# A change to a kernel

A Trainium2 kernel in Tile. Each change is traced through the code before it is run; then its result is given, and at the end why.

## The inputs

From the reference program:

~~~python
D_MODEL = 1024
BATCH = 1
SEQ = 512
DEPTH = 2
GRID_W = 64
CTX_LEN = 256
N_Q_HEADS = 8
N_KV_HEADS = 2
GQA_GROUP = N_Q_HEADS // N_KV_HEADS
HEAD_DIM = 128
ATTN_WIDTH = N_Q_HEADS * HEAD_DIM
KV_WIDTH = N_KV_HEADS * HEAD_DIM
ROPE_THETA = 10000.0
ROPE_FREQS = HEAD_DIM // 4
Q_BLOCK = 128
ATTN_SCALE = 1.0 / math.sqrt(HEAD_DIM)
GMLP_WIDTH = D_MODEL
GMLP_GROUPS = 4
GMLP_GROUP_DIM = GMLP_WIDTH // GMLP_GROUPS
CHUNK = 128
CONV_WIDTH = D_MODEL
CONV_KERNEL = 31
CONV_PAD = CONV_KERNEL // 2
N_BRANCHES = 3
D_FF = 4 * D_MODEL
EPS = 1e-6
Q_OFF = 0
K_OFF = Q_OFF + ATTN_WIDTH
V_OFF = K_OFF + KV_WIDTH
GU_OFF = V_OFF + KV_WIDTH
GV_OFF = GU_OFF + GMLP_WIDTH
CG_OFF = GV_OFF + GMLP_WIDTH
GATE_OFF = CG_OFF + 2 * CONV_WIDTH
IN_COLS = GATE_OFF + N_BRANCHES * D_MODEL
DEPTH_2 = 1
HEAD_DIM_2 = 64
GDN_HEADS = 6
GDN_CONV = 4
GDN_CHUNK = 64
GDN_WIDTH = GDN_HEADS * HEAD_DIM_2
NSA_HEADS = 6
NSA_KV_HEADS = 2
NSA_GROUP = NSA_HEADS // NSA_KV_HEADS
CMP_LEN = 32
WINDOW = 512
def setup_inputs(seed=0):
    out = dict(first_inputs(seed))
    for name, value in second_inputs(seed + 1).items():
        if name != "x":
            out[name + "_2"] = value
    return out
def setup_inputs(seed=0):
    import zlib
    import numpy as np
    out = dict(_drawn_inputs(seed))
    spreads = {}
    factors = {'ctx': 4.208,
     'q_norm_g': 8.0,
     'k_norm_g': 8.0,
     'conv_b': 7.147,
     'conv_norm_b': 8.0,
     'norm_mix_2': 5.479,
     'gdn_norm_2': 8.0,
     'nsa_q_norm_2': 8.0,
     'nsa_k_norm_2': 8.0,
     'cmp_pos_2': 6.276,
     'norm_ffn_2': 4.411}
    for name, (base, spread) in spreads.items():
        noise = np.random.default_rng([zlib.crc32(name.encode()), seed]).standard_normal(out[name].shape)
        drawn = base * np.exp(spread * noise) if base else spread * noise
        out[name] = __import__('jax').numpy.asarray(drawn.astype(out[name].dtype))
    for name, factor in factors.items():
        out[name] = (out[name] * factor).astype(out[name].dtype)
    return out
~~~

## The kernel

This version passes the check below. Parts that the changes do not touch are left out, as marked.

~~~python
import math
from contextlib import ExitStack
import numpy as np
import concourse.bass as bass
import concourse.tile as tile
from concourse import mybir
F32 = mybir.dt.float32
F32R = mybir.dt.float32r
AF = mybir.ActivationFunctionType
ALU = mybir.AluOpType
AX = mybir.AxisListType.X
PSUM = bass.MemoryType.PSUM
DRAM = bass.MemoryType.DRAM
P = 128
D = 1024
KT = 8
S = 512
NCTX = 256
EPS = 1e-6
CW = 256
Q0, K0, V0, GU0, GV0, CG0, CG1, GA0, GG0, GC0 = (
    0, 1024, 1280, 1536, 2560, 3584, 4608, 5632, 6656, 7680)
PC_MIXPRE, PC_MIXPOST, PC_FFPRE, PC_FFPOST, PC_CB, PC_CNG, PC_CNB, PC_GN = range(0, 64, 8)
# ... lines 24 to 29 left out
class FM:
    def __init__(self, b, n, T, dt, name, new=None):
        self.b, self.n, self.T, self.dt, self.name = b, n, T, dt, name
        self.new = new or b.t
        self.per = S // T
        self.tiles = {}
    def k(self, i):
        t = i // self.per
        if t not in self.tiles:
            self.tiles[t] = self.new(f"{self.name}{t}", self.dt)
        o = (i % self.per) * self.T
        return self.tiles[t][:, o:o + self.T]
class Cols:
    def __init__(self, fm, c0, c1):
        self.fm, self.c0, self.c1, self.T = fm, c0, c1, c1 - c0
    def k(self, i):
        return self.fm.k(i)[:, self.c0:self.c1]
class Tiles:
    def __init__(self, tiles):
        self.tiles, self.T = tiles, S
    def k(self, i):
        return self.tiles[i]
HALVES = ((0, 256), (256, 512))
NB = {"n": 5, "e": 2, "wr": 4, "wh": 4, "wl": 4, "gl": 3, "sm": 32, "t": 51}
class Parts:
    def __init__(self, b, n, T, dt, name, new=None):
        self.T = T
        self.parts = [FM(b, n, 256, dt, f"{name}{i}", new) for i in range(T // 256)]
    def cut(self, c0, c1):
        return [(self.parts[a // 256], a, a + 256) for a in range(c0, c1, 256)]
class Stream:
    def __init__(self, name, T, ctx):
        self.name, self.T, self.nt, self.ctx = name, T, T // P, ctx
        self.halves = HALVES if T == S else ((0, T),)
def advance(g, n=1):
    for _ in range(n):
# ... lines 66 to 68 left out
def interleave(a, b, na, nb):
    la = lb = True
    while la or lb:
        la = la and advance(a, na)
        lb = lb and advance(b, nb)
class Builder:
    def __init__(self, es, tc, I):
# ... lines 76 to 81 stand in the diff
        self.sp = ent(tc.tile_pool(name="sp", bufs=4))
        self.tp = ent(tc.tile_pool(name="tp", bufs=NB["t"]))
        self.dp = ent(tc.tile_pool(name="dp", bufs=1, space=DRAM))
        self.bg = []
        self.bg_rate = 0.0
        self.bg_acc = 0.0
        self.in_bg = False
    def nm(self, name):
        self.uid += 1
        return f"{name}_{self.uid}"
    def fy(self, name, dt=F32):
        return self.xp.tile([P, S], dt, tag="fy", bufs=self.nfy, name=self.nm(name))
    def t(self, name, dt=F32):
        return self.tp.tile([P, S], dt, tag="t", name=self.nm(name))
    def n(self, name, T=S, dt=F32):
        return self.sp.tile([P, S], dt, tag="n", bufs=NB["n"], name=self.nm(name))[:, 0:T]
    def e(self, name, T=S, dt=F32):
        return self.sp.tile([P, S], dt, tag="e", bufs=NB["e"], name=self.nm(name))[:, 0:T]
    def psum(self, name="g"):
        return self.ps.tile([P, 512], F32, tag="g", bufs=4, name=self.nm(name))
    def psum2(self, name="s"):
        if self.ps_y:
            return self.ps.tile([P, 512], F32, tag="y", bufs=4, name=self.nm(name))
        return self.ps.tile([P, 1024], F32, tag="s2", bufs=2, name=self.nm(name))
    def small(self, n, name="sm"):
        return self.sp.tile([P, 24], F32, tag="sm", bufs=NB["sm"], name=self.nm(name))[:, 0:n]
    def tick(self, w=1.0):
        if self.in_bg:
            return
        self.bg_acc += self.bg_rate * w
        while self.bg and self.bg_acc >= 1.0:
            self.bg_acc -= 1.0
            self.run_bg()
    def run_bg(self):
        self.in_bg = True
        self.bg.pop(0)()
        self.in_bg = False
    def flush_bg(self):
        while self.bg:
            self.run_bg()
        self.bg_acc = 0.0
    def keeping(self, load, passes=2, num=KT):
        kept = {}
        def run(number):
            n = NB["wh"] if number < passes - 1 else 0
            ks = list(range(num))[::-1] if number % 2 else list(range(num))
            for i, k in enumerate(ks):
                W = kept.pop(k, None)
                if W is None:
                    W = load(k)
                if i >= num - n:
                    kept[k] = W
# ... lines 134 to 141 stand in the diff
        lo = self.wp.tile([P, KT * P], F32R, tag="wl", bufs=NB["wl"], name=self.nm("wl"))[:, 0:n]
        nc.scalar.copy(hi, raw)
# ... lines 144 to 149 stand in the diff
        raw = self.wp.tile([P, KT * P], F32, tag="wr", bufs=NB["wr"], name=self.nm("wr"))
        nc.sync.dma_start(raw, ap)
        for u in range(2):
            hi, lo = self.t("wth", F32R), self.t("wtl", F32R)
            self.split(raw[:, u * S:(u + 1) * S], hi, lo)
            r += [[w[:, k * P:(k + 1) * P] for w in (hi, lo)] for k in range(4)]
        return r
    def mm3(self, ps, a, b, start, stop):
        mm = self.nc.tensor.matmul
        mm(ps, a[0], b[0], start=start, stop=False)
        mm(ps, a[0], b[1], start=False, stop=False)
        mm(ps, a[1], b[0], start=False, stop=stop)
    def gemm(self, ps, W, act, n=P, ks=range(KT), first=0, last=KT - 1):
# ... lines 163 to 172 stand in the diff
        for k in range(KT):
            self.mm3(ps, [x.k(k)[:, j * P:(j + 1) * P] for x in act], W[k], k == 0, k == KT - 1)
    def split(self, src, hi, lo):
        self.nc.scalar.copy(hi, src)
        self.nc.vector.tensor_sub(lo, src, hi.bitcast(F32))
    def colsum(self, acc, T, ps=None):
        ps = self.psum2("cs") if ps is None else ps
        for j in range(T // P):
            self.nc.tensor.matmul(ps[:, j:j + 1], acc[:, j * P:(j + 1) * P], self.ones, start=True, stop=True)
        return ps[:, :T // P]
    def rsqrt(self, ss, n, scale, post=None, rows=P):
        nc = self.nc
        v = self.small(n)[0:rows]
        nc.vector.tensor_scalar(v, ss, scale, EPS, op0=ALU.mult, op1=ALU.add)
        r = self.small(n)[0:rows]
        nc.gpsimd.tensor_tensor(r, v, self.mhalf[0:rows].to_broadcast([rows, n]), ALU.pow)
        if post is not None:
            r2 = self.small(n)[0:rows]
            nc.vector.tensor_scalar(r2, r, post, None, op0=ALU.mult)
            return r2
        return r
    def bcast(self, col, T, ps=None):
        ps = self.psum2("bc") if ps is None else ps
        for j in range(T // P):
            self.nc.tensor.transpose(ps[:, j * P:(j + 1) * P],
                                     col[:, j:j + 1].to_broadcast([P, P]), self.ident)
        return ps[:, :T]
    def add_sq(self, acc, src, k, tile, eng=None):
        nc = self.nc
        if k == 0:
            nc.scalar.activation(acc, src, AF.Square)
        else:
            sq = tile("sq", acc.shape[1])
            nc.scalar.activation(sq, src, AF.Square)
            (eng or nc.gpsimd).tensor_tensor(acc, acc, sq, ALU.add)
    def row_scale(self, acc, T):
        return self.rsqrt(self.colsum(acc, T), T // P, 1.0 / D)
    def norm_apply(self, x, T, bc, A, B, hi, lo, ks=range(KT)):
        nc = self.nc
        for k in ks:
            u = self.n("u", T)
            nc.vector.tensor_mul(u, x.k(k), bc)
            f = self.n("f", T)
            if B is None:
                nc.scalar.activation(hi.k(k), u, AF.Copy, scale=A[:, k:k + 1])
                nc.gpsimd.tensor_scalar(f, u, A[:, k:k + 1], 1.0, op0=ALU.mult, op1=ALU.mult)
            else:
                nc.scalar.activation(hi.k(k), u, AF.Identity, scale=A[:, k:k + 1], bias=B[:, k:k + 1])
                nc.gpsimd.tensor_scalar(f, u, A[:, k:k + 1], B[:, k:k + 1], op0=ALU.mult, op1=ALU.add)
            nc.vector.tensor_tensor(lo.k(k), f, hi.k(k).bitcast(F32), ALU.subtract)
    def new_act(self, T, name, n=KT):
        return [FM(self, n, T, F32R, name + "h"), FM(self, n, T, F32R, name + "l")]
    def load_x(self, dram, T, name):
        x = FM(self, KT, T, F32, name)
        per = S // T
        for k in range(0, KT, per):
            x.k(k)
            self.nc.sync.dma_start(x.tiles[k // per], dram[:, k * T:(k + per) * T])
        return x
    def load_half(self, x, dram, i):
        T = dram.shape[1] // KT
        src = dram.rearrange("p (k t) -> p k t", t=T)
        for k in range(0, KT, 2):
            x.k(k)
            self.nc.sync.dma_start(x.tiles[k // 2].rearrange("p (k t) -> p k t", t=256),
                                   src[:, k:k + 2, i * 256:i * 256 + 256])
    def store_half(self, x, dram, i):
        T = dram.shape[1] // KT
        dst = dram.rearrange("p (k t) -> p k t", t=T)
        for k, t in x.tiles.items():
            self.nc.sync.dma_start(dst[:, 2 * k:2 * k + 2, i * 256:i * 256 + 256],
                                   t.rearrange("p (k t) -> p k t", t=256))
    def store_x(self, x, dram):
        for i, t in x.tiles.items():
            self.nc.sync.dma_start(dram[:, i * S:(i + 1) * S], t)
    def setup(self):
        nc, I = self.nc, self.I
# ... lines 250 to 258 left out
    def setup_layers(self, pool):
        nc, I = self.nc, self.I
# ... lines 261 to 263 left out
        sc = pool.tile([P, 2 * KT], F32, name="scc")
        nc.scalar.activation(sc, self.cc, AF.Silu)
        self.st = pool.tile([P, KT, 32], F32, name="adast")
# ... lines 267 to 269 left out
        for l in range(2):
# ... lines 271 to 273 left out
            self.mod.append(pool.tile([P, 12, 2, 4], F32, name=f"mod{l}"))
    def setup_rope(self):
        nc, I, pool = self.nc, self.I, self.lp
# ... lines 277 to 281 left out
        nc, I, pool = self.nc, self.I, self.xp
# ... lines 283 to 289 left out
    def ada_jobs(self, l, c0, c1):
        nc = self.nc
        jobs = []
# ... lines 293 to 296 left out
            raw = self.wp.tile([P, KT * P], F32, tag="wr", bufs=NB["wr"], name=self.nm("wr"))
# ... lines 298 to 307 left out
        def end(c):
# ... lines 309 to 318 left out
            del v[c]
        for c in range(c0, c1):
            for g in range(4):
                jobs.append(lambda c=c, g=g: chunk(c, g))
                if g == 1 and c > c0:
                    jobs.append(lambda c=c: end(c - 1))
            jobs.append(lambda c=c: row(c))
        return jobs + [lambda: None, lambda: end(c1 - 1)]
    def vec(self, l, i, s):
        return self.mod[l][:, 2 * i:2 * i + 2, s, :]
    def fold(self, l, s, i, pc, plus_one, name):
        nc = self.nc
        r = self.lp.tile([P, KT], F32, tag=f"fold{s}_{i}", bufs=2, name=self.nm(name))
        g = self.pcol[l][:, pc:pc + KT].rearrange("p (a b) -> p a b", b=4)
        nc.vector.scalar_tensor_tensor(r.rearrange("p (a b) -> p a b", b=4), self.vec(l, i, s),
                                       1.0 if plus_one else 0.0, g, op0=ALU.add, op1=ALU.mult)
        return r
    def shift(self, l, s, i, name):
        r = self.lp.tile([P, KT], F32, tag=f"shift{s}_{i}", bufs=2, name=self.nm(name))
# ... lines 338 to 346 stand in the diff
        nc.scalar.activation(a, ps, AF.Copy, scale=g)
        r = self.n("rr", T)
        nc.scalar.activation(r[0:64], ps[64:128], AF.Copy, scale=g[64:128])
        nc.scalar.activation(r[64:128], ps[0:64], AF.Copy, scale=g[0:64])
        nc.vector.tensor_mul(a, a, self.cos[:, t0:t0 + T])
# ... lines 352 to 390 stand in the diff
        W = len(kvs) * 256
        nk = W // P
        vt = [[v.k(j) for v in V] for (K, V) in kvs for j in range(2)]
        qs, work = {}, {}
        def project(hd, part):
            if part == 0:
                qs[hd] = [self.psum("q")[:, :T], self.win(l, Q0 + hd * P)]
                self.gemm(*qs[hd], h, ks=range(0, 4))
                return
            ps, w = qs[hd]
            self.gemm(ps, w, h, ks=range(4, 8))
            sq = self.n("hsq", T)
            nc.scalar.activation(sq, ps, AF.Square)
            if st.ctx:
                a = self.n("qa", T)
                nc.scalar.activation(a, ps, AF.Copy, scale=g)
            else:
                a = self.rope(ps, T, 0, g)
            q = [self.t("qh", F32R)[:, :T], self.t("ql", F32R)[:, :T]]
            self.split(a, *q)
            qs[hd] = [q, sq]
        def stats(hd):
            q, sq = qs[hd]
            ss = self.colsum(sq, T, self.psum("cs"))
            qs[hd] = [q, self.rsqrt(ss, st.nt, 1.0 / P, post=1.0 / math.sqrt(P))]
# ... lines 416 to 448 left out
        def values(hd, qp):
            PT = work.pop((hd, qp))
            kv = hd // 4
# ... lines 452 to 461 left out
        for t in range(first, n + lv):
# ... lines 463 to 465 left out
            if nqp == 2:
                if 0 <= hd < 8:
                    project(hd, part)
                if part == 0 and 0 <= hd - 1 < 8:
                    stats(hd - 1)
            else:
                if 0 <= hd < 8:
                    project(hd, 0)
                    project(hd, 1)
                if 0 <= hd - 1 < 8:
                    stats(hd - 1)
            if 0 <= t - lv < n:
                values(*units[t - lv])
            if 0 <= t - lt < n:
# ... lines 480 to 485 stand in the diff
        for k in range(n):
            self.split(x.k(k), r[0].k(k), r[1].k(k))
        return r
    def branch(self, st, l, h, act, wname, gate0, merged, ahead, out=None):
        nc, T = self.nc, st.T
        sg = FM(self, KT, T, F32, "sg")
        def gate(k):
            pg = self.psum("pg")[:, :T]
            self.gemm(pg, self.win(l, gate0 + k * P), h)
            nc.scalar.activation(sg.k(k), pg, AF.Sigmoid)
            self.tick()
        for k in range(ahead):
            gate(k)
# ... lines 499 to 505 stand in the diff
                nc.vector.tensor_mul(sg.k(k), pb, sg.k(k))
                nc.gpsimd.tensor_tensor(merged.k(k), merged.k(k), sg.k(k), ALU.add)
            if out:
                self.split(merged.k(k), out[0].k(k), out[1].k(k))
            self.tick()
            if k + ahead < KT:
                gate(k + ahead)
    def gmlp(self, st, l, h):
        nc, T = self.nc, st.T
        gv = [[self.t("gv") for _ in range(2)] for _ in range(st.nt)]
        ss = [self.small(4) for _ in range(st.nt)]
        for c in range(4):
            W = self.win_tok(l, GV0 + c * CW)
            for j in range(st.nt):
                ps = self.psum("gv")[:, :CW]
                self.gemm_tok(ps, W, h, j)
                o = (c % 2) * CW
                dst = gv[j][c // 2][:, o:o + CW]
                nc.scalar.activation(dst, ps, AF.Gelu_apprx_tanh)
                junk = self.e("junk", CW)
                nc.scalar.activation(junk, dst, AF.Square, accum_out=ss[j][:, c:c + 1])
                self.tick(0.5)
        for j in range(st.nt):
            s1 = self.small(1)
            nc.vector.tensor_reduce(s1, ss[j], AX, ALU.add)
            rs = self.rsqrt(s1, 1, 1.0 / D)
# ... lines 532 to 534 left out
        pend = None
# ... lines 536 to 549 left out
        for k in range(KT):
# ... lines 551 to 556 left out
            pend = (k, u)
        finish(*pend)
        return act
    def conv_jobs(self, st, l, h, Y):
        nc, T = self.nc, st.T
        pc = self.pcol[l]
        jobs = []
# ... lines 564 to 594 left out
    def conv_act_jobs(self, st, l, Y, act):
        nc, T = self.nc, st.T
# ... lines 597 to 606 left out
            nc.vector.tensor_scalar(mu, self.colsum(v["ss"], T), 1.0 / D, None, op0=ALU.mult)
            v["mu"] = mu
        def square():
            bc = self.bcast(v["mu"], T)
# ... lines 611 to 615 left out
        def scale():
            v["rs"] = self.row_scale(v["acc"], T)
        def bcast():
            v["bc"] = self.bcast(v["rs"], T)
        def apply(k):
            nc.vector.tensor_mul(Y.k(k), Y.k(k), v["bc"])
# ... lines 622 to 630 left out
    def acc(self, T, name="acc"):
        return self.sp.tile([P, 256], F32, tag="acc", bufs=4, name=self.nm(name))[:, 0:T]
    def norm_jobs(self, x, T, rs, A, B, hv):
        v = {}
        def step(k):
            if k == 0:
                v["bc"] = self.bcast(rs() if callable(rs) else rs, T)
            self.norm_apply(x, T, v["bc"], A, B, *hv, ks=(k,))
        return [lambda k=k: step(k) for k in range(KT)]
    def chain_jobs(self, y, T, acc, G, x, A, B, hv, done=None):
        nc = self.nc
        v = {}
        def a():
            v["r"] = self.row_scale(acc(), T)
        def b():
            bc = self.bcast(v["r"], T)
            v["acc"] = self.acc(T, "xacc")
            for k in range(KT):
                u = self.n("ru", T)
                nc.vector.tensor_mul(u, y.k(k), bc)
                nc.vector.scalar_tensor_tensor(x.k(k), u, G[:, k:k + 1], x.k(k), op0=ALU.mult, op1=ALU.add)
                self.add_sq(v["acc"], x.k(k), k, self.n, nc.vector if k == KT - 1 else None)
        def c():
            v["r"] = self.row_scale(v["acc"], T)
        def d():
            self.norm_apply(x, T, self.bcast(v["r"], T), A, B, *hv)
            if done:
                done()
        nop = lambda: None
        return [a, b, nop, nop, nop, c, d]
    def spread(self, jobs, units):
# ... lines 662 to 674 stand in the diff
            self.spread(conv, 45.0)
            merged = FM(self, KT, T, F32, "m" + st.name)
            act = self.new_act(T, "os")
            for k in range(KT):
                self.split(O.k(k), act[0].k(k), act[1].k(k))
            del O
            self.branch(st, l, h, lambda: act, "w_attn_o", GA0, merged, 4)
            self.setup_gmlp(l)
            act = self.gmlp(st, l, h)
            self.branch(st, l, h, lambda: act, "w_gmlp_o", GG0, merged, 2)
            self.flush_bg()
        act = self.new_act(T, "c")
        self.spread(self.conv_act_jobs(st, l, Y, act), None)
        self.run_bg()
        out = self.new_act(T, "m" + st.name)
        def rest():
            self.spread(jobs(), 7.0 if st.ctx else None)
            return act
        self.branch(st, l, h, rest, "w_conv_o", GC0, merged, KT, out)
        self.flush_bg()
        return out
    def ff(self, sts, hs, w1, w2, pre, tail, after, jobs=()):
# ... lines 697 to 707 left out
        def up(k, W, si, c0, c1):
            T, q, k = c1 - c0, k // KT, k % KT
            ps = self.psum("f1")[:, :T]
            self.gemm(ps, W, [Cols(x, c0, c1) for x in hs[si]])
            r = self.e("relu", T)
            nc.scalar.activation(r, ps, AF.Relu)
            cut = (lambda x: [(x, c0, c1)]) if q < 3 else (lambda x: x.cut(c0, c1))
            parts = list(zip(*(cut(x) for x in hidden(q)[si])))
            for (hi, a, b), _ in parts:
                o = slice(a, b) if q < 3 else slice(0, 256)
                nc.scalar.activation(hi.k(k)[:, o], r[:, a - c0:b - c0], AF.Square)
            nc.gpsimd.tensor_tensor(r, r, r, ALU.mult)
            for (hi, a, b), (lo, _, _) in parts:
                o = slice(a, b) if q < 3 else slice(0, 256)
                nc.vector.tensor_tensor(lo.k(k)[:, o], r[:, a - c0:b - c0], hi.k(k)[:, o].bitcast(F32), ALU.subtract)
        def down(q, hid, k, W, si, c0, c1, acc=None, first=False):
            T = c1 - c0
            ps = self.psum("f2")[:, :T]
            seg = (lambda x: Cols(x, c0, c1)) if q < 3 else (lambda x: x.parts[c0 // 256])
            if q:
                self.gemm(ps, W, [seg(x) for x in hid[si]])
            else:
                self.gemm(ps, W, [seg(x) for x in hid[si]], ks=range(KT)[::-1], first=KT - 1, last=0)
            for y, a, b in ys[si].cut(c0, c1):
                p = ps[:, a - c0:b - c0]
                if q == 0:
                    nc.scalar.copy(y.k(k), p)
                else:
                    nc.vector.tensor_add(y.k(k), p, y.k(k))
                if acc is not None:
                    self.add_sq(acc, y.k(k), not first, self.e)
# ... lines 739 to 750 stand in the diff
        def last(passes):
            load = self.keeping(lambda k: self.wload(w2(k, 3)), len(passes))
            for n, (si, a, b) in enumerate(passes):
                acc = self.acc(b - a, "facc")
                for i, (k, W) in enumerate(load(n)):
                    down(3, hids[3], k, W, si, a, b, acc, i == 0)
                    self.tick()
                self.spread(tail(si, a, b, ys[si].parts[a // 256], lambda acc=acc: acc), None)
        for q in range(4):
            for si in [list(range(len(sts)))] if q < 3 else [[s] for s in range(len(sts))][::-1]:
                for k in range(KT + extra if q < 2 else q * KT, (q + 1) * KT):
                    W = self.wload(w1(k))
                    for s in si:
                        up(k, W, s, 0, sts[s].T)
                    self.tick()
                if q == 3 and si != [0]:
                    last([(si[0], 0, sts[si[0]].T)])
            if q < 3:
                hid = hids.pop(q)
                for k in range(KT):
                    W = self.wload(w2(k, q))
                    for si, st in enumerate(sts):
                        down(q, hid, k, W, si, 0, st.T)
                    self.tick()
                del hid
        self.flush_bg()
        last([(0, *c) for c in HALVES])
        del hids[3]
        after()
        self.flush_bg()
    def first_block(self):
# ... lines 782 to 792 stand in the diff
            for k in range(KT):
                self.add_sq(acc, x.k(k), k, self.n, nc.vector)
            r = self.row_scale(acc, T)
# ... lines 796 to 857 stand in the diff
                acc = self.acc(256, "wacc")
                for n, (k, W) in enumerate(load(i)):
                    ps = self.psum("wo")[:, :256]
                    self.gemm(ps, W, [Cols(m, c0, c1) for m in mg])
                    nc.scalar.copy(y.k(k), ps)
                    self.add_sq(acc, y.k(k), n, self.e)
                    self.tick()
                pre = self.chain_jobs(y, 256, lambda acc=acc: acc, G1[0], x, A2[0], B2[0],
                                      [Cols(z, c0, c1) for z in h2[0]],
                                      lambda x=x, i=i: self.store_half(x, dst, i))
# ... lines 868 to 873 stand in the diff
                s, i = sts[si].ctx, c0 // 256
                x = FM(self, KT, 256, F32, f"xn{s}{i}")
                if s:
                    self.load_half(x, dram["c1"], 0)
                else:
                    self.load_half(x, dram[f"x{2 * l + 1}"], i)
                if s not in h:
                    h[s] = self.new_act(sts[si].T, "hb" if last else "hn")
                hv = [Cols(z, c0, c1) for z in h[s]]
                if last:
                    return self.chain_jobs(y, T, acc, G2[s], x, self.nm2, None, hv,
                                           lambda: self.store_half(x, dram["x4"], i))
                An, Bn = self.fold(1, s, 1, PC_MIXPRE, True, "A"), self.shift(1, s, 0, "B")
                return self.chain_jobs(y, T, acc, G2[s], x, An, Bn, hv,
                                       None if s else lambda: self.store_half(x, dram["x2"], i))
            def after():
                if last:
                    self.project_pre(h[0])
                    return
# ... lines 893 to 899 stand in the diff
            del h2
            if not last:
                kvs = [kvs[0], kvs[1], kvs["c"]]
        return h[0], dram["x4"]
    def setup2(self):
        nc, I, pool = self.nc, self.I, self.bp
# ... lines 906 to 940 left out
        nc.scalar.activation(y, ps, AF.Copy, scale=col(3))
# ... lines 942 to 951 left out
        for hd in range(2):
# ... lines 953 to 959 left out
    def nsa_q(self, ps, t):
        nc = self.nc
        sq = self.n("nsq")
# ... lines 963 to 970 left out
    def nsa_q_stats(self, t):
        nc = self.nc
        tp = self.psum2("nqt")
        sq = self.nsq.pop(t)
# ... lines 975 to 1039 left out
    def project_pre(self, h):
        I = self.I
# ... lines 1042 to 1045 left out
        for c0, c1 in HALVES:
# ... lines 1047 to 1059 left out
    def project_first(self, h):
        I = self.I
# ... lines 1062 to 1071 left out
        nc, I = self.nc, self.I
# ... lines 1073 to 1095 left out
    def k_tok(self, h):
# ... lines 1097 to 1100 left out
        W = [[w[:, k * n:(k + 1) * n] for w in Wc] for Wc in self.Wk for k in range(Wc[0].shape[1] // n)]
        for j in range(4):
# ... lines 1103 to 1105 left out
            sq = self.e("ksq", CW)
            nc.scalar.activation(sq, ps[:, :CW], AF.Square)
            ss = self.small(4)
# ... lines 1109 to 1112 left out
    def kv_tok(self, h):
# ... lines 1114 to 1116 left out
        W = self.wload_tok(self.I["w_in2t"])
        for j in range(4):
# ... lines 1119 to 1121 left out
            if j % 2:
# ... lines 1123 to 1126 left out
                nc.scalar.activation(self.ksx[:, 32:] if x == 0 else self.kwf, tp, AF.Copy,
                                     scale=self.c["c2"][:, 37 + x:38 + x])
                yield
    def compress(self, i):
# ... lines 1131 to 1135 left out
        for hd in range(2):
# ... lines 1137 to 1145 left out
                raw = self.wp.tile([P, KT * P], F32, tag="wr", bufs=NB["wr"], name=self.nm("cw1"))
# ... lines 1147 to 1162 left out
        for hd in range(2):
# ... lines 1164 to 1170 left out
        sq = self.n("csq")[0:31, 0:P]
        nc.scalar.activation(sq, po, AF.Square)
        ss = self.small(2)[0:31]
# ... lines 1174 to 1181 left out
    def gdn_prep(self):
# ... lines 1183 to 1189 left out
        def rows(p):
            tps = {}
            for what in "kqv":
# ... lines 1193 to 1201 left out
                sq = self.n("gsq")
                nc.scalar.activation(sq, tp, AF.Square)
                ss = self.small(8)
# ... lines 1205 to 1268 left out
    def gdn_inverse(self):
# ... lines 1270 to 1281 left out
        def mm4(ps, a, b):
            for x in range(4):
                xs = slice(x * P, (x + 1) * P)
# ... lines 1285 to 1361 left out
    def gdn_scan(self):
        nc, c = self.nc, self.c
        h64 = lambda a: a.rearrange("p (a b) -> p a b", b=64)
        bc = lambda a: a.unsqueeze(2).to_broadcast([a.shape[0], a.shape[1], 64])
# ... lines 1366 to 1370 left out
        state = lambda: self.bp.tile([P, 384], F32, tag="S", bufs=3, name=self.nm("S"))
        St = state()
        nc.gpsimd.memset(St, 0.0)
        oT, late = {}, {}
        def out1(j, po):
            o = oT[j] = self.t("oT")[:, 0:384]
            nc.vector.tensor_mul(h64(o), h64(po[:, 0:384]), bc(self.rq[:, j, :]))
            sq = self.n("osq", 384)
            nc.scalar.activation(sq, o, AF.Square)
            ss = self.small(6)
# ... lines 1381 to 1426 left out
    def out2(self, k, src):
        hi, lo = self.t("y2h", F32R), self.t("y2l", F32R)
        self.split(src, hi, lo)
        self.y2[0][k], self.y2[1][k] = hi, lo
    def nsa(self):
# ... lines 1432 to 1437 left out
        def scores(n, i):
# ... lines 1439 to 1445 left out
            if i == 0:
# ... lines 1447 to 1451 left out
                sc, sk, sw = s[:, 0:32], s[:, 32:160], s[:, 160:288]
            else:
# ... lines 1454 to 1457 left out
                sc, sk, sw = s[:, 0:32] if o else None, s[:, o:o + w], s2[:, 0:w]
# ... lines 1459 to 1569 left out
    def second_block(self, h, xin, out):
        nc, I = self.nc, self.I
        sx = Stream("x", S, 0)
        xd = self.dp.tile([P, KT * S], F32, name="x5")
        self.y2 = [{}, {}]
        with self.tc.tile_pool(name="bp", bufs=1) as self.bp:
# ... lines 1576 to 1581 left out
        h2 = self.new_act(S, "h4")
        pre = []
        load = self.keeping(lambda k: self.wload(I["w_out2"][k, 0]))
        for i, (c0, c1) in enumerate(HALVES):
# ... lines 1586 to 1595 left out
            def scale(acc=acc, v=v):
# ... lines 1597 to 1601 left out
            pre = [scale, apply]
# ... lines 1603 to 1614 left out
        with self.tc.tile_pool(name="ff2", bufs=1) as self.xp:
            self.ff([sx], [h2], lambda n: I["w_ff1_2"][n, 0], lambda n, q: I["w_ff2_2"][n, q], pre, tail,
                    lambda: None)
def build(tc, I, out):
    with ExitStack() as es:
        b = Builder(es, tc, I)
        b.setup()
        with tc.tile_pool(name="lp", bufs=1) as lp:
            b.ps_y = False
            with tc.tile_pool(name="ps", bufs=4, space=PSUM) as b.ps:
# ... lines 1625 to 1627 left out
        with tc.tile_pool(name="ps2", bufs=4, space=PSUM) as b.ps:
# ... lines 1629 to 1645 left out
    T, N = x.shape
# ... lines 1647 to 1655 left out
def layout(i):
# ... lines 1657 to 1678 left out
    qkv, z, ba, q, kv, gate, u = np.split(w, [1152, 1536, 1548, 1932, 2700, 2718], axis=1)
# ... lines 1680 to 1712 left out
    sc = (a % 64)[:, None] - np.arange(64)[None]
# ... lines 1714 to 1729 left out
    for g, wd in enumerate((2, 4, 8, 16)):
# ... lines 1731 to 1747 left out
~~~

## The check

Each version is built for the chip and then run in the instruction-level simulator with its race detector on. The run must end, and the outputs must be finite and agree with the reference within bounds. A version can fail by a data race, a semaphore race, a deadlock, NaN or inf, wrong values, a read of memory that it has not written, or a refusal by the build. The simulator fills memory that was never written with NaN and refuses most reads of bytes that still belong to an earlier tile. Tile gives a tile its slot at its first write; tiles of one tag take their slots in the order in which the code first writes them, while other ready work may be reordered; a deadlock over slots is found when the kernel is built.

## Change 1, to the kernel above

~~~diff
--- before.py
+++ after.py
@@ -76,6 +76,7 @@
         self.tc, self.nc, self.I = tc, tc.nc, I
         self.uid = 0
         self.wcount = self.pool_share = 0
+        self.wmode, self.wd = None, {}
         ent = es.enter_context
         self.cp = ent(tc.tile_pool(name="cp", bufs=1))
         self.wp = ent(tc.tile_pool(name="wp", bufs=2))
@@ -134,8 +135,16 @@
                 yield k, W
                 del W
         return run
-    def wload(self, ap, n=KT * P):
+    def wload(self, ap, n=KT * P, key=None):
         nc = self.nc
+        if key and self.wmode == "load":
+            self.wcount += 1
+            r = []
+            for u, tag in enumerate(("wr", "wr") if self.wcount % 3 == 0 else ("wh", "wl")):
+                w = self.wp.tile([P, KT * P], F32R, tag=tag, bufs=NB[tag], name=self.nm(tag))[:, 0:n]
+                nc.sync.dma_start(w, self.wd[key][u][:, 0:n])
+                r.append(w)
+            return r
         raw = self.wp.tile([P, KT * P], F32, tag="wr", bufs=NB["wr"], name=self.nm("wr"))[:, 0:n]
         nc.sync.dma_start(raw, ap)
         hi = self.wp.tile([P, KT * P], F32R, tag="wh", bufs=NB["wh"], name=self.nm("wh"))[:, 0:n]
@@ -144,6 +153,10 @@
         self.wcount += 1
         eng = nc.gpsimd if self.pool_share and self.wcount % self.pool_share == 0 else nc.vector
         eng.tensor_tensor(lo, raw, hi.bitcast(F32), ALU.subtract)
+        if key and self.wmode == "store" and key not in self.wd:
+            self.wd[key] = [self.dp.tile([P, KT * P], F32R, name=self.nm("wd")) for _ in range(2)]
+            for w, d in zip((hi, lo), self.wd[key]):
+                nc.sync.dma_start(d[:, 0:n], w)
         return hi, lo
     def wload_t(self, ap):
         nc, r = self.nc, []
@@ -163,10 +176,10 @@
         for k in ks:
             w = W[k] if len(W) == KT else [w[:, k * n:(k + 1) * n] for w in W]
             self.mm3(ps, w, [x.k(k) for x in act], k == first, k == last)
-    def wload_tok(self, ap):
+    def wload_tok(self, ap, key=None):
         r = []
         for u in range(2):
-            W = self.wload(ap[u])
+            W = self.wload(ap[u], key=key and key + (u,))
             r += [[w[:, k * CW:(k + 1) * CW] for w in W] for k in range(4)]
         return r
     def gemm_tok(self, ps, W, act, j):
@@ -338,9 +351,9 @@
         self.nc.vector.tensor_copy(r.rearrange("p (a b) -> p a b", b=4), self.vec(l, i, s))
         return r
     def win(self, l, c0):
-        return self.wload(self.I["w_in"][l, c0 // P, 0])
+        return self.wload(self.I["w_in"][l, c0 // P, 0], key=("w_in", l, c0))
     def win_tok(self, l, c0):
-        return self.wload_tok(self.I["w_in_t"][l, (c0 - GV0) // CW if c0 >= GV0 else 4])
+        return self.wload_tok(self.I["w_in_t"][l, (c0 - GV0) // CW if c0 >= GV0 else 4], ("w_in_t", l, c0))
     def rope(self, ps, T, t0, g):
         nc = self.nc
         a = self.n("ra", T)
@@ -352,39 +365,50 @@
         nc.gpsimd.tensor_tensor(r, r, self.sin[:, t0:t0 + T], ALU.mult)
         nc.vector.tensor_add(a, a, r)
         return a
-    def kv(self, st, l, h, c0, c1):
-        nc, T = self.nc, c1 - c0
-        hv = [Cols(x, c0, c1) for x in h]
+    def kv(self, l, parts):
+        nc = self.nc
         g = self.pcol[l][:, PC_KN:PC_KN + 1]
-        K, V = self.new_act(T, "k" + st.name, 2), self.new_act(256, "v" + st.name, T // P)
-        pend = []
+        r, pend = [], []
+        hv = [[Cols(x, c0, c1) for x in h] for _, h, c0, c1 in parts]
+        for i, (st, h, c0, c1) in enumerate(parts):
+            T = c1 - c0
+            r.append([(self.new_act(256, "k" + st.name, 2), self.new_act(256, "v" + st.name, 2))
+                      for _ in range(T // 256)])
+        Wk = [None, None]
         for m in range(2):
-            ps = self.psum("k")[:, :T]
-            self.gemm(ps, self.win(l, K0 + m * P), hv)
-            sq = self.n("ksq", T)
-            nc.scalar.activation(sq, ps, AF.Square)
-            if st.ctx:
-                a = self.n("ka", T)
-                nc.scalar.activation(a, ps, AF.Copy, scale=g)
-            else:
-                a = self.rope(ps, T, c0, g)
-            pend.append((a, sq))
-            self.tick()
+            Wk[m] = self.win(l, K0 + m * P)
+            for i, (st, h, c0, c1) in enumerate(parts):
+                T = c1 - c0
+                ps = self.psum("k")[:, :T]
+                self.gemm(ps, Wk[m], hv[i])
+                sq = self.n("ksq", T)
+                nc.scalar.activation(sq, ps, AF.Square)
+                if st.ctx:
+                    a = self.n("ka", T)
+                    nc.scalar.activation(a, ps, AF.Copy, scale=g)
+                else:
+                    a = self.rope(ps, T, c0, g)
+                pend.append((i, m, T, a, sq))
+                self.tick()
         W = self.win_tok(l, V0)
-        for j in range(T // P):
-            ps = self.psum("v")[:, :CW]
-            self.gemm_tok(ps, W, hv, j)
-            self.split(ps, V[0].k(j), V[1].k(j))
-            if j == 0:
-                ss = [self.colsum(sq, T) for _, sq in pend]
-                rs = [self.rsqrt(x, T // P, 1.0 / P) for x in ss]
-            self.tick()
-        for m, (a, sq) in enumerate(pend):
-            bc = self.bcast(rs[m], T)
+        ss = None
+        for i, (st, h, c0, c1) in enumerate(parts):
+            for j in range((c1 - c0) // P):
+                ps = self.psum("v")[:, :CW]
+                self.gemm_tok(ps, W, hv[i], j)
+                V = r[i][j // 2][1]
+                self.split(ps, V[0].k(j % 2), V[1].k(j % 2))
+                if ss is None:
+                    ss = [self.colsum(sq, T) for _, _, T, _, sq in pend]
+                    rs = [self.rsqrt(x, p[2] // P, 1.0 / P) for x, p in zip(ss, pend)]
+                self.tick()
+        for x, (i, m, T, a, sq) in zip(rs, pend):
+            bc = self.bcast(x, T)
             nc.vector.tensor_mul(a, a, bc)
-            self.split(a, K[0].k(m), K[1].k(m))
-        return K, V
-    def attention(self, st, l, h, kvs, fill=()):
+            for u, (K, _) in enumerate(r[i]):
+                self.split(a[:, u * 256:u * 256 + 256], K[0].k(m), K[1].k(m))
+        return [kv for x in r for kv in x]
+    def attention(self, st, l, h, kvs, fill=(), beside=()):
         nc, T, nqp = self.nc, st.T, st.nt // 2
         g = self.pcol[l][:, PC_QN:PC_QN + 1]
         O = FM(self, KT, T, F32, "o" + st.name)
@@ -480,6 +504,10 @@
                 turn(*units[t - lt])
             if t in (-1, 0) and fill:
                 fill.pop(0)()
+            if beside:
+                beside.pop(0)()
+        for j in beside:
+            j()
         return O
     def split_fm(self, x, n, T, name):
         r = self.new_act(T, name, n)
@@ -499,7 +527,7 @@
         act = act()
         for k in range(KT):
             pb = self.psum("pb")[:, :T]
-            self.gemm(pb, self.wload(self.I[wname][l, k, 0]), act)
+            self.gemm(pb, self.wload(self.I[wname][l, k, 0], key=(wname, l, k)), act)
             if wname == "w_attn_o":
                 nc.vector.tensor_mul(merged.k(k), pb, sg.k(k))
             else:
@@ -662,13 +690,13 @@
         self.flush_bg()
         self.bg = list(jobs)
         self.bg_rate = len(self.bg) / units + 1e-6 if units else 1.0
-    def mixer(self, st, l, h, kvs, early=(), jobs=lambda: ()):
+    def mixer(self, st, l, h, kvs, early=(), jobs=lambda: (), beside=()):
         nc, T = self.nc, st.T
         with self.tc.tile_pool(name=f"mx{st.name}{l}", bufs=1) as self.xp:
             Y = FM(self, KT, T, F32, "y" + st.name)
             conv = self.conv_jobs(st, l, h, Y)
             fill, conv = conv[:2], conv[2:]
-            O = self.attention(st, l, h, kvs, fill)
+            O = self.attention(st, l, h, kvs, fill, beside)
             n = len(conv) // (len(early) + 1)
             for i, j in enumerate(early):
                 conv.insert((n + 1) * (i + 1) - 1, j)
@@ -739,12 +767,9 @@
         extra = len(sts) == 1
         self.spread(pre, None)
         load = self.keeping(lambda k: self.wload(w1(k)), num=KT + extra)
-        for n, (c0, c1) in enumerate(HALVES):
+        for n, (si, c0, c1) in enumerate([(0, *c) for c in HALVES] if extra else [(0, 0, S), (1, 0, NCTX)]):
             for k, W in load(n):
-                for si in range(1, len(sts)):
-                    if not n:
-                        up(k, W, si, 0, sts[si].T)
-                up(k, W, 0, c0, c1)
+                up(k, W, si, c0, c1)
                 self.tick()
             if n == 0:
                 self.spread(jobs, 45.0)
@@ -782,11 +807,11 @@
         nc, I = self.nc, self.I
         sx, sc = Stream("x", S, 0), Stream("c", NCTX, 1)
         dram = {n: self.dp.tile([P, KT * (S if n[0] == "x" else NCTX)], F32, name=n)
-                for n in ("x1", "x2", "x3", "x4", "c1", "yc")}
+                for n in ("x1", "x2", "x3", "x4", "c1")}
         jobs = self.ada_jobs(0, 0, 4)
         for j in jobs[:-1]:
             j()
-        ci = self.load_x(I["ctxT"], NCTX, "ci")
+        ci, xi = self.load_x(I["ctxT"], NCTX, "ci"), self.load_x(I["xT"], S, "xi")
         rs = {}
         def stats(s, x, T):
             acc = self.n("acc", T)
@@ -796,62 +821,40 @@
             rs[s] = self.lp.tile([P, T // P], F32, name=f"rs{s}")
             nc.vector.tensor_copy(rs[s], r)
         stats(1, ci, NCTX)
+        stats(0, xi, S)
         jobs[-1]()
         self.setup_rope()
         h, kvs = {}, []
         for l in range(2):
             last = l == 1
-            A = [self.fold(l, s, 1, PC_MIXPRE, True, "A") for s in range(2)]
-            B = [self.shift(l, s, 0, "B") for s in range(2)]
             if not last:
-                h[1] = self.new_act(NCTX, "hc")
+                A = [self.fold(l, s, 1, PC_MIXPRE, True, "A") for s in range(2)]
+                B = [self.shift(l, s, 0, "B") for s in range(2)]
+                h[1], h[0] = self.new_act(NCTX, "hc"), self.new_act(S, "hx")
                 self.norm_apply(ci, NCTX, self.bcast(rs[1], NCTX), A[1], B[1], *h[1])
-                del ci
-                kvc = self.kv(sc, l, h[1], 0, NCTX)
-                self.pool_share = 2
-                xs = {}
-                def more():
-                    xs["x"] = self.load_x(I["xT"], S, "xi")
-                    return [lambda: stats(0, xs["x"], S)]
-                mg = self.mixer(sc, l, h[1], [kvc], jobs=more)
-                xi = xs.pop("x")
-                self.pool_share = 0
-                h[0] = self.new_act(S, "hx")
-                self.spread(self.norm_jobs(xi, S, rs[0], A[0], B[0], h[0]), 7.0)
-                y = FM(self, KT, NCTX, F32, "yc")
-                self.run_bg()
-                for k in range(KT):
-                    ps = self.psum("woc")[:, :NCTX]
-                    self.gemm(ps, self.wload(I["w_out"][l, k, 0]), mg)
-                    nc.scalar.copy(y.k(k), ps)
-                    self.tick()
-                self.flush_bg()
-                self.store_x(y, dram["yc"])
-                del xi, y
-                kvs = [self.kv(sx, l, h[0], *c) for c in HALVES] + [kvc]
+                self.norm_apply(xi, S, self.bcast(rs[0], S), A[0], B[0], *h[0])
+                del ci, xi
+                kvc, = self.kv(l, [(sc, h[1], 0, NCTX)])
+                hd = [self.dp.tile([P, KT * NCTX], F32R, name=f"hc{i}") for i in range(2)]
+                for x, d in zip(h.pop(1), hd):
+                    self.store_x(x, d)
+                kvs = self.kv(l, [(sx, h[0], 0, S)]) + [kvc]
+                self.wmode = "store"
             late = {}
             h2, sts = [], [sx]
-            def context():
+            def folds():
                 late["G1"] = [self.fold(l, s, 2, PC_MIXPOST, False, "G1") for s in range(2)]
                 late["A2"] = [self.fold(l, s, 4, PC_FFPRE, True, "A2") for s in range(2)]
                 late["B2"] = [self.shift(l, s, 3, "B2") for s in range(2)]
                 late["G2"] = [self.fold(l, s, 5, PC_FFPOST, False, "G2") for s in range(2)]
-                if last:
-                    return ()
-                y, x = self.load_x(dram["yc"], NCTX, "yc"), self.load_x(I["ctxT"], NCTX, "xc")
-                acc = self.acc(NCTX, "cacc")
-                for k in range(KT):
-                    self.add_sq(acc, y.k(k), k, self.n)
-                h2.append(self.new_act(NCTX, "hc2"))
-                sts.append(sc)
-                return self.chain_jobs(y, NCTX, lambda: acc, late["G1"][1], x, late["A2"][1], late["B2"][1],
-                                       h2[0], lambda: self.store_x(x, dram["c1"]))
-            mg = self.mixer(sx, l, h[0], kvs, self.ada_jobs(0, 4, 12) if not last else (), context)
+                return ()
+            mg = self.mixer(sx, l, h[0], kvs, self.ada_jobs(0, 4, 12) if not last else (), folds)
+            h.pop(0)
             G1, A2, B2, G2 = (late[n] for n in ("G1", "A2", "B2", "G2"))
             h2.insert(0, self.new_act(S, "hx2"))
             src, dst = (I["xT"] if l == 0 else dram["x2"]), dram[f"x{2 * l + 1}"]
             pre = []
-            load = self.keeping(lambda k: self.wload(I["w_out"][l, k, 0]))
+            load = self.keeping(lambda k: self.wload(I["w_out"][l, k, 0], key=("w_out", l, k)))
             for i, (c0, c1) in enumerate(HALVES):
                 x, y = FM(self, KT, 256, F32, f"xm{i}"), FM(self, KT, 256, F32, f"yx{i}")
                 self.load_half(x, src, i)
@@ -868,6 +871,29 @@
                 if i == 0:
                     self.spread(pre, None)
             del x, y, mg
+            if not last:
+                self.wmode = "load"
+                sts.append(sc)
+                h[1] = [FM(self, KT, NCTX, F32R, f"hc{p}") for p in "hl"]
+                for x, d in zip(h[1], hd):
+                    for i in range(4):
+                        x.k(2 * i)
+                        nc.sync.dma_start(x.tiles[i], d[:, i * S:(i + 1) * S])
+                self.bg = []
+                mg = self.mixer(sc, l, h[1], [kvc], beside=list(pre))
+                del h[1], kvc
+                x, y = self.load_x(I["ctxT"], NCTX, "xc"), FM(self, KT, NCTX, F32, "yc")
+                acc = self.acc(NCTX, "cacc")
+                for k in range(KT):
+                    ps = self.psum("woc")[:, :NCTX]
+                    self.gemm(ps, self.wload(I["w_out"][l, k, 0], key=("w_out", l, k)), mg)
+                    nc.scalar.copy(y.k(k), ps)
+                    self.add_sq(acc, y.k(k), k, self.e)
+                h2.append(self.new_act(NCTX, "hc2"))
+                pre = self.chain_jobs(y, NCTX, lambda acc=acc: acc, G1[1], x, A2[1], B2[1], h2[1],
+                                      lambda x=x: self.store_x(x, dram["c1"]))
+                del x, y, mg
+                self.wmode = None
             h, kvs, xn = {}, {}, {}
             def tail(si, c0, c1, y, acc):
                 T = c1 - c0
@@ -893,7 +919,7 @@
                 for key, st, c in (("c", sc, (0, NCTX)), (0, sx, HALVES[0]), (1, sx, HALVES[1])):
                     if key == 1:
                         self.flush_bg()
-                    kvs[key] = self.kv(st, 1, h[st.ctx], *c)
+                    kvs[key], = self.kv(1, [(st, h[st.ctx], *c)])
             with self.tc.tile_pool(name=f"ff{l}", bufs=1) as self.xp:
                 self.ff(sts, h2, lambda n: I["w_ff1"][l, n, 0], lambda n, q: I["w_ff2"][l, n, q], pre, tail, after,
                         self.ada_jobs(1, 0, 12) if not last else ())
~~~

### Trace

**Step 1. The hunks.**
- `__init__`: adds `self.wmode` (None) and `self.wd` (empty).
- `wload`: takes `key`. In "load" mode it DMAs two F32R tiles (tags "wr", or "wh" and "wl") from `self.wd[key]`. In "store" mode it DMAs `hi` and `lo` to two new F32R DRAM tiles from `dp`.
- `wload_tok`, `win`, `win_tok`: pass keys on.
- `kv`: takes a list of parts, loads each weight once, and returns 256-column (K, V) pairs in tag "t".
- `attention`, `mixer`: gain `beside`, jobs popped once per trip.
- `branch`: gives a key for `wname`.
- `ff`: the two streams go one after the other within each `load(n)` pass.
- `first_block`: x and context are both normed first; context `h` goes to DRAM (`hd`, F32R); the x mixer runs in "store" mode, then the context mixer in "load" mode with the last x chain as `beside`; `yc` leaves DRAM.

**Step 2. Names in `__init__` and keys.** `self.wd` is read only under `key and self.wmode == "load"`. Does each loaded key exist? In layer 0 the x mixer runs first with "store" set, and its calls use `("w_in", l, c0)`, `("w_in_t", l, c0, u)` and `(wname, l, k)`. The w_out loop stores `("w_out", 0, 0..7)` on pass 0, as `keeping` loads all eight there. The context mixer is the same function with the same `l`, so the printed keys are the same. The K and V keys are asked for while `wmode` is None. No KeyError in the printed lines; the bodies of `conv_jobs` and `setup_gmlp` are left out.

**Step 3. Are the spilled bytes written before they are read?** Each weight store is `nc.sync.dma_start(d[:, 0:n], w)` with n = 1024, and each weight load takes `[:, 0:n]` with the same n. The DRAM tiles are Tile tiles, so Tile orders load after store by its RAW tracking. Names come from `nm("wd")`, unique; `dp` has bufs=1, but the older dict of `x1..c1` from one call site already needs separate storage per name. Nothing overlaps.

**Step 4. Is each new DMA legal for its queue?** Four new transfers use `nc.sync`:
- `nc.sync.dma_start(d[:, 0:n], w)`: source `hi` or `lo`, F32R; destination F32R DRAM.
- `nc.sync.dma_start(w, self.wd[key][u][:, 0:n])`: F32R to F32R.
- `self.store_x(x, d)`, which runs `nc.sync.dma_start(dram[:, i * S:(i + 1) * S], t)` with `t` from `new_act(NCTX, "hc")`, F32R, and `d` from `self.dp.tile([P, KT * NCTX], F32R, ...)`.
- `nc.sync.dma_start(x.tiles[i], d[:, i * S:(i + 1) * S])` into `FM(self, KT, NCTX, F32R, ...)`.

Equal dtypes on both sides look like a plain copy. The Trainium skill's page "DMA: Bandwidth & Descriptors" says otherwise for this dtype: a float32r source is read as float32, so a transfer with a float32r destination is always a cast; casting during DMA belongs to the software path issued from GpSimd, and the restriction is enforced at build time. `nc.sync` is the hardware path. None of the four lines bitcasts to F32, though the code does so elsewhere (`hi.bitcast(F32)` in `split`).

Is the destination really float32r? `F32R = mybir.dt.float32r`, and `FM.k` builds its tile with `self.dt`. `store_x` slices without changing dtype. Printed DMAs of the earlier version go to F32: `raw` in `wload`, `load_x`, `load_half`, and the `dram` dict. So this is the first F32R destination in printed code, and the rule forbids it on this queue.

**Step 5. Which is met first?** In program order: the norms, `kvc, = self.kv(...)`, then `for x, d in zip(h.pop(1), hd): self.store_x(x, d)`. Here T = 256, so `per` = 2 and `x.tiles` has four tiles; the first is i = 0, `hd[0][:, 0:512]` from tile "hch0". That DMA is issued while the kernel is being traced, with no condition around it beyond `not last`, which holds at l = 0. The weight spills follow it.

**Step 6. `kv` by hand.** For x, one part of T = 512. `r[0]` has two pairs, each two K tiles and two V tiles of [P, 512] (n = 2, T = 256, per = 2). m = 0 leaves `a`, `sq` in tag "n"; m = 1 adds `sq`, `ra`, `rr`: five live of five, and `rr` ends in `rope`. V: j = 0..3 goes to `r[0][0]`, `[0]`, `[1]`, `[1]` with `k(j % 2)`. `ss` holds two psum2 tiles of two. The last loop splits `a[:, 0:256]` and `a[:, 256:512]` into the two pairs. For later calls with a 256 part, `kvs[key],` unpacks one pair. Shapes agree.

**Step 7. Slots of tag "t" (51).** Start: ci 4, xi 8, hc 8, hx 16 = 36. At the end of w_out's second half: mg 16, kvc 4, x0 4, x1 4, y1 4, h2 16 = 48. Start of the context mixer: h2 16, x1 and y1 8, kvc 4, reloaded hc 8 = 36, plus Y 4 and O 4 and two per head in flight. No cycle appears in what is printed; the attention `work` tiles lie in omitted lines.

**Step 8. Jobs in `beside`.** i = 0's chain is spread at rate 1.0 over 8 ticks for 7 jobs, so `self.bg = []` drops nothing. The i = 1 list holds `x=x, i=i` and `acc=acc` as defaults; `dst` stays layer 0's. `list(pre)` is a copy, so `pop` works; leftovers run after the loop. Job `b` takes "n" tiles two at a time beside one pending `sq`: within five.

**Step 9. `ff` and `h2`.** `h2` is [hx2, hc2] and `sts` [sx, sc], matching si 0 and 1. With two streams the passes are (0, 0, 512) and (1, 0, 256); with one, the two halves. `load` has passes = 2, both cases have two. The indices close.

**Step 10. Weighing.** The values, slots and orders that can be followed hold up. The fault is at the four F32R transfers on `nc.sync`; by the rule cited it is a casting DMA on a queue that cannot cast, certain on every schedule and met while building, at the first `store_x` of the context activations. The remaining doubt is whether the builder treats F32R to F32R as a cast. The forecast is a refusal by the build.

Verdict before the run: the build refuses it (chance of passing: 22 in 100).

### Result

The version was refused by the build.

~~~text
ValueError: only gpsimd can initiate dmas that cast (dtypes that differ, or float32r to float32r), but attempted to cast in_=AP(tensor=Tile(name='hch0_70_353', shape=VecI64([128, 512]), dtype=dt.float32r, base_partition=0, manual_sbuf_range=None, manual_base_name=None, donated_from=None), offset=0, ap=[[512, 128], [1, 512]], const_val=None, runtime_checks=(), dep_tracking_offset=None) to out=AP(tensor=Tile(name='hc0_641', shape=VecI64([128, 2048]), dtype=dt.float32r, base_partition=0, manual_sbuf_range=None, manual_base_name=None, donated_from=None), offset=0, ap=[[2048, 128], [1, 512]], const_val=None, runtime_checks=(), dep_tracking_offset=None)
  line 1770, in kernel: build(tc, aps, out)
  line 1652, in build: h, xd = b.first_block()
  line 840, in first_block: self.store_x(x, d)
  line 260, in store_x: self.nc.sync.dma_start(dram[:, i * S:(i + 1) * S], t)
~~~

## Trying a fix

Step 4 found this fault. The message's `hch0_70_353`, [128, 512] float32r, is the first context tile and `hc0_641`, [128, 2048], is `hd[0]`; `store_x` joins them on `nc.sync`. The other three transfers share the slip. Stores need float32 views, and loads into float32r tiles need the casting queue.

~~~diff
--- before.py
+++ after.py
@@ -143,5 +143,5 @@
             for u, tag in enumerate(("wr", "wr") if self.wcount % 3 == 0 else ("wh", "wl")):
                 w = self.wp.tile([P, KT * P], F32R, tag=tag, bufs=NB[tag], name=self.nm(tag))[:, 0:n]
-                nc.sync.dma_start(w, self.wd[key][u][:, 0:n])
+                nc.gpsimd.dma_start(w, self.wd[key][u][:, 0:n])
                 r.append(w)
             return r
@@ -155,7 +155,7 @@
         eng.tensor_tensor(lo, raw, hi.bitcast(F32), ALU.subtract)
         if key and self.wmode == "store" and key not in self.wd:
-            self.wd[key] = [self.dp.tile([P, KT * P], F32R, name=self.nm("wd")) for _ in range(2)]
+            self.wd[key] = [self.dp.tile([P, KT * P], F32, name=self.nm("wd")) for _ in range(2)]
             for w, d in zip((hi, lo), self.wd[key]):
-                nc.sync.dma_start(d[:, 0:n], w)
+                nc.sync.dma_start(d[:, 0:n], w.bitcast(F32))
         return hi, lo
     def wload_t(self, ap):
@@ -836,7 +836,8 @@
                 del ci, xi
                 kvc, = self.kv(l, [(sc, h[1], 0, NCTX)])
-                hd = [self.dp.tile([P, KT * NCTX], F32R, name=f"hc{i}") for i in range(2)]
+                hd = [self.dp.tile([P, KT * NCTX], F32, name=f"hc{i}") for i in range(2)]
                 for x, d in zip(h.pop(1), hd):
-                    self.store_x(x, d)
+                    for i, t in x.tiles.items():
+                        nc.sync.dma_start(d[:, i * S:(i + 1) * S], t.bitcast(F32))
                 kvs = self.kv(l, [(sx, h[0], 0, S)]) + [kvc]
                 self.wmode = "store"
@@ -879,5 +880,5 @@
                     for i in range(4):
                         x.k(2 * i)
-                        nc.sync.dma_start(x.tiles[i], d[:, i * S:(i + 1) * S])
+                        nc.gpsimd.dma_start(x.tiles[i], d[:, i * S:(i + 1) * S])
                 self.bg = []
                 mg = self.mixer(sc, l, h[1], [kvc], beside=list(pre))
~~~

Both kinds of store now move float32 to float32 on `nc.sync`, and both kinds of load cast on GpSimd, which may; values rounded once should come back unchanged. The larger risk was hidden: `kvc` keeps 4 tiles of tag "t" through the x mixer. In the gmlp branch h 16, act 16, merged 8, two of sg and a nearly full Y of 8 likely bring the total past 51, which would be a deadlock over slots. Chance of passing: 42 in 100.

The patched version deadlocked.

~~~text
DeadlockException: Deadlock detected!
Tile sg2_1182_5560 (needed by I-5561, InstActivation from kernel.py::523) is waiting for a slot of tag 't' of pool 'tp' (bufs=51); all of that tag's slots are held by gh0_1039_4813, gh1_1052_4879, gh2_1064_4936, gh3_1077_4997, gh4_1089_5058, gh5_1116_5198, gh6_1128_5259, gh7_1133_5282, gl0_1040_4814, gl1_1053_4880, gl2_1065_4937, gl3_1078_4998, gl4_1090_5059, gl5_1117_5199, gl6_1129_5260, gl7_1134_5283, hxh0_95_414, hxh1_99_422, hxh2_103_430, hxh3_107_438, hxh4_111_446, hxh5_115_454, hxh6_119_462, hxh7_123_470, hxl0_96_417, hxl1_100_425, hxl2_104_433, hxl3_108_441, hxl4_112_449, hxl5_116_457,  [cut]
Tile adat_1214_5755 (needed by I-5756, InstMatmult from kernel.py::324) is waiting for a slot of tag 'g' of pool 'ps' (bufs=4); all of that tag's slots are held by pb_1200_5668, pg_1176_5525, pg_1191_5619, pg_1207_5717.
[cut]
~~~

### A second try, on top of the first

The first fault is gone, since the build passes `store_x`; the slot shortage it hid now shows. `sg2` waits for one of the 51 slots of tag "t". The part of the list shown before the cut holds `gh` and `gl`, 16 tiles, and `hxh` and the start of `hxl`, 16 in full. `merged` adds 8 and `sg` up to two or three, and Y nears its 8, which already approaches 51. The change adds 4: `kvc`, two K and two V tiles, which `self.mixer(sc, l, h[1], [kvc], beside=list(pre))` reads only after this mixer. Their release therefore lies behind the waiting gate. The line for `adat` and tag 'g' likely follows from the same stall. A repair can free these four after the x attention, so they go to DRAM as the context activations do, and return in new tiles before the context mixer. More slots could overrun SBUF.

~~~diff
--- before.py
+++ after.py
@@ -840,4 +840,7 @@
                     for i, t in x.tiles.items():
                         nc.sync.dma_start(d[:, i * S:(i + 1) * S], t.bitcast(F32))
+                kd = [self.dp.tile([P, S], F32, name=self.nm("kvd")) for _ in range(4)]
+                for x, d in zip([z for p in kvc for z in p], kd):
+                    nc.sync.dma_start(d, x.tiles[0].bitcast(F32))
                 kvs = self.kv(l, [(sx, h[0], 0, S)]) + [kvc]
                 self.wmode = "store"
@@ -882,4 +885,8 @@
                         nc.gpsimd.dma_start(x.tiles[i], d[:, i * S:(i + 1) * S])
                 self.bg = []
+                kvc = [[FM(self, 2, 256, F32R, f"kc{p}{q}") for q in "hl"] for p in "kv"]
+                for x, d in zip([z for p in kvc for z in p], kd):
+                    x.k(0)
+                    nc.gpsimd.dma_start(x.tiles[0], d)
                 mg = self.mixer(sc, l, h[1], [kvc], beside=list(pre))
                 del h[1], kvc
~~~

After the x attention the old `kvc` tiles have no later reader, so the gmlp branch should hold the same set of "t" tiles as in the version that passed. At the reload the count is about 36: h2 16, x1 and y1 8, `hc` 8 and `kvc` 4. Both K rows and both V rows of each tile are written before the spill. The doubt left is a later fault in omitted lines: keys, attention's own tiles, or PSUM slots beside the chain. Chance of passing: 58 in 100.

The patched version passed the check.

The run confirms the pair: with the float32r transfers mended and `kvc` put away, the build and the check pass (not run on a chip). The patch cures both faults and keeps the context mixer behind the x mixer; it gives up holding the context's K and V on chip during the x mixer, adding four stores and four reloads. The first try's word "need" is too strong: by the message, GpSimd could also issue the stores without a float32 view, and loads could likely stay on `nc.sync` with `bitcast(F32)` on their SBUF side. The first half of the patch ran without the second and met the deadlock; the second half never ran without the first.

## Why change 1 failed

The rule behind the refusal is on the Trainium skill's page "DMA: Bandwidth & Descriptors" and in the message: a float32r source is read as float32, so a float32r destination always casts, and only GpSimd may start a casting DMA. Before the change the printed `nc.sync` loads and stores had F32 on both sides.

The deadlock has its own rule. Tiles of one tag take their slots in the order of their first writes, and a slot is free again only after its tile's last use. A tile whose next reader stands behind a phase therefore counts in that phase's peak, even when nothing there touches it. In the kernel before the change the context mixer ran first, so the x attention was the last reader of `kvc`. The change moved a reader behind the x mixer and left `NB["t"]` at 51. The printed part of the message is cut before any `kvc` tile is named; that these four tip the count is borne out by the last patch, which puts only them away and passes.

On a chip. The build refuses this version, so no program exists and nothing reaches a chip.

The trace in hindsight. The forecast was right, and step 4 decided it, with step 5 naming the right first transfer. The result settles the doubt in step 10: the builder does treat F32R to F32R as a cast.

The trace missed the second fault. Step 7 says "No cycle appears in what is printed", and step 10 says that the slots that can be followed hold up. Step 7 counted the start of the kernel, the end of w_out and the start of the context mixer, but not the gmlp branch of the x mixer, where h, act, `merged`, Y, `sg` and the waiting `kvc` meet. The deadlock came there, once the refusal was gone.

Two smaller statements are false. Step 1 says that in `ff` the two streams go one after the other within each `load(n)` pass, but with two streams each pass runs one stream, as step 9 has it. Step 2 says that `self.wd` is read only in "load" mode, but the "store" branch reads it too, in `key not in self.wd` and `zip((hi, lo), self.wd[key])`; no KeyError follows. Step 2 rested partly on the left-out bodies of `conv_jobs` and `setup_gmlp`; the patched version passed without a KeyError.

To carry over. When a change spills float32r tiles to DRAM or reloads them by a DMA that GpSimd does not issue, check that both sides are seen as F32, by a bitcast or by the tile's dtype, because equal float32r dtypes still count as a cast; and when it moves a reader behind a long phase, count the tiles kept for that reader in every slot peak of the phase.
